# A change to a kernel

A Trainium2 kernel in raw Bass. Each change is traced through the code before it is run; then its result is given, and at the end why.

## The inputs

From the reference program:

~~~python
D_MODEL = 1024
BATCH = 1
SEQ = 256
DEPTH = 2
N_META = 16
ATT_BLOCK = 128
ATT_HEADS = 16
ATT_HEAD_DIM = 64
DN_HEADS = 8
DN_HEAD_DIM = 128
DN_CONV = 4
DN_CHUNK = 64
FFN_DIM = 2816
FFN_CONV = 3
N_ATTN_LAYERS = (DEPTH + 1) // 2
N_DN_LAYERS = DEPTH // 2
ATT_HD = ATT_HEADS * ATT_HEAD_DIM
DN_HD = DN_HEADS * DN_HEAD_DIM
ATT_IN = 4 * ATT_HD + ATT_HEADS
DN_IN = 4 * DN_HD + 2 * DN_HEADS
EPS = 1e-6
NEG = -1e30
N_A = DEPTH // 2
N_B = DEPTH - N_A
H_A = 16
NOPE_A = 64
ROPE_A = 32
V_A = 64
Q_LORA = 768
KV_LORA = 256
WIDTH_A = H_A * V_A
QBLOCK = 128
H_B = 16
HD_B = 64
WIDTH_B = H_B * HD_B
MOBA_BLOCK = 256
MOBA_TOPK = 3
QCHUNK = 8
THETA = 10000.0
LN_EPS = 1e-5
RMS_EPS = 1e-6
ALPHA = (2 * DEPTH) ** 0.25
BETA = (8 * DEPTH) ** (-0.25)
_drawn_inputs = setup_inputs
def setup_inputs(seed=0):
    out = dict(first_inputs(seed))
    for name, value in second_inputs(seed + 1).items():
        if name != "x":
            out[name + "_2"] = value
    return out
def setup_inputs(seed=0):
    import zlib
    import numpy as np
    out = dict(_drawn_inputs(seed))
    spreads = {}
    factors = {'mla_q_norm_2': 8.0, 'mla_kv_norm_2': 8.0}
    for name, (base, spread) in spreads.items():
        noise = np.random.default_rng([zlib.crc32(name.encode()), seed]).standard_normal(out[name].shape)
        drawn = base * np.exp(spread * noise) if base else spread * noise
        out[name] = __import__('jax').numpy.asarray(drawn.astype(out[name].dtype))
    for name, factor in factors.items():
        out[name] = (out[name] * factor).astype(out[name].dtype)
    return out
~~~

## The kernel

This version passes the check below. Parts that the changes do not touch are left out, as marked.

~~~python
from contextlib import ExitStack
import numpy as np
import concourse.bass as bass
from concourse import mybir
F32 = mybir.dt.float32
F32R = mybir.dt.float32r
ALU = mybir.AluOpType
ACT = mybir.ActivationFunctionType
AX = mybir.AxisListType.X
P = 128
D = 1024
KT = D // P
# ... lines 13 to 17 left out
FT = FFN // P
# ... lines 19 to 22 left out
TP = C * NC
PAD = TP - T
SLOTS = 3
LEVELS = 5
BASE = 8
HALF = 16
# ... lines 29 to 34 stand in the diff
LN_EPS = 1e-5
QL, KVL = 6, 2
BLK_A = [(0, META), (META, META + P), (META + P, T)]
BLK_B = [(META, META + P), (META + P, T)]
def tables():
    t = {}
    t["ident"] = np.eye(P)
    t["ones"] = np.ones((P, P))
    t["head_ones"] = np.kron(np.eye(2), np.ones((64, 64)))
# ... lines 44 to 94 left out
    late = np.concatenate([(j == i // BASE * BASE + k) * 1.0 for k in range(1, BASE)], 1)
# ... lines 96 to 98 left out
def table_columns():
    at, where = 0, {}
    for name, a in tables().items():
        where[name] = (a.shape[0], at, a.shape[1])
# ... lines 103 to 108 left out
def param_columns():
    at, where = 0, {}
    for name, n in PARAMS:
        where[name] = (at, n)
# ... lines 113 to 117 left out
STREAM = [("w_forget", "s16", 1), ("w_attn", "attn", PAIRS), ("w_attn_out", "out", 2), ("w_up0", "up", FT // 2),
# ... lines 119 to 121 left out
KIND = {name: kind for name, kind, _ in STREAM}
UNITS = {name: n for name, _, n in STREAM}
NEXT = {a[0]: b[0] for a, b in zip(STREAM, STREAM[1:])}
class Steps:
    def __init__(self, eng, sem):
        self.eng, self.sem, self.base, self.n = eng, sem, 0, 0
# ... lines 128 to 131 left out
    def settle(self, upto=None):
        self.eng.wait_ge(self.sem, self.base + (self.n if upto is None else upto))
    def loop(self, start, stop, per, body):
        before = self.base + self.n
# ... lines 136 to 139 left out
        self.base, self.n = 0, before + (stop - start) * per
def wait(eng, sem, value):
    if not isinstance(value, int) or value > 0:
        eng.wait_ge(sem, value)
def build(nc, x, table, params, w, out):
    tcol, tw = table_columns()
    pcol, pw = param_columns()
    unit0, at = {}, 0
# ... lines 148 to 151 left out
    with ctx:
        def sb(name, shape, rows=P):
            return ctx.enter_context(nc.sbuf_tensor(name, [rows, *shape], F32))
        def sem(name):
            return ctx.enter_context(nc.semaphore(name))
        banks = ctx.enter_context(nc.psum_tensor("banks", [P, 8, 512], F32))
        bank = [banks[:, i, :] for i in range(8)]
# ... lines 159 to 162 left out
        ctx.enter_context(nc.sbuf_tensor("slab", [P, SLAB // 4 + 16], F32))
# ... lines 164 to 182 left out
        x_op, o_op = (x_hi, x_lo), (o_hi, o_lo)
        sq = sb("sq", [SLOTS, T])
        root = sb("root", [T])
        rstd = sb("rstd", [T])
        root2 = sb("root2", [T])
        rstd2 = sb("rstd2", [T])
# ... lines 189 to 196 left out
        ident, ones, head_ones = tb("ident"), tb("ones"), tb("head_ones")
        eps = {"rms": tb("rms_eps"), "rms_row": tb("rms_eps_row"), "ln_row": tb("ln_eps_row")}
        tokens_in = [sem("tokens_in_0"), sem("tokens_in_1")]
        prime_out = sb("prime_out", [1])
        primed = sem("primed")
        s_in, tables_in, mla_in = sem("s_in"), sem("tables_in"), sem("mla_in")
        early = tcol["rot64"][1]
        loaded = [sem(f"chunk{i}_loaded") for i in range(4)]
        hi_done, lo_done, chunk_used = sem("hi_done"), sem("lo_done"), sem("chunk_used")
        xt_ready, xh_ready, x_ready, ones_ready = sem("xt_ready"), sem("xh_ready"), sem("x_ready"), sem("ones_ready")
        act_step, dve_step, pool_step = sem("act_step"), sem("dve_step"), sem("pool_step")
        sq_ready, sq_used = sem("sq_ready"), sem("sq_used")
# ... lines 209 to 214 stand in the diff
        q_sq, k_sq = sb("q_sq", [T]), sb("k_sq", [T])
        t_sin, th = sb("t_sin", [T]), sb("th", [T])
        q_n, k_n = put("q_n", [T]), put("k_n", [T])
        q_h, k_1 = put("q_h", [2 * SEQ]), put("k_1", [SEQ])
        v_s = put("v_s", [3, P])
# ... lines 220 to 231 left out
        put.at = rest
        lat_op = put("lat_hi", [KT, T], dtype=F32R), put("lat_lo", [KT, T], dtype=F32R)
        kr_raw, kr_cos, kr_sin = (put(n, [SEQ]) for n in ("kr_raw", "kr_cos", "kr_sin"))
        q_copied, k_copied = sem("q_copied"), sem("k_copied")
        q_side, k_side = sem("q_side"), sem("k_side")
        qk_root = sem("qk_root")
        q_ready, k_ready, v_ready, gate_ready, th_ready = (sem(n) for n in (
            "q_ready", "k_ready", "v_ready", "gate_ready", "th_ready"))
        vf_ready, vt_done = sem("vf_ready"), sem("vt_done")
        o_ready, lat_ready, lat_hi_ready, lat_t = sem("o_ready"), sem("lat_ready"), sem("lat_hi_ready"), sem("lat_t")
        s_done, s_taken, max_ready, exp_done, p_ready = (sem(n) for n in (
            "s_done", "s_taken", "max_ready", "exp_done", "p_ready"))
        pt_done, pt_taken, o_done, o_taken = (sem(n) for n in ("pt_done", "pt_taken", "o_done", "o_taken"))
        small_done, rows_ready, kr_seen, kr_rot, kr_ready = (sem(n) for n in (
            "small_done", "rows_ready", "kr_seen", "kr_rot", "kr_ready"))
        ln_scaled = sem("ln_scaled")
        z_known, ln_done = sem("z_known"), sem("ln_done")
# ... lines 249 to 251 left out
        prod_ready, hid_hi_ready = sem("prod_ready"), sem("hid_hi_ready")
# ... lines 253 to 256 left out
        put.at = 0
# ... lines 258 to 277 left out
        put_o.at = O_AT
# ... lines 279 to 282 left out
        put_o.at = inv_at
        inv_r = put_o("inv_r", [2, T], dtype=F32R)
        put_x.at = X_AT
# ... lines 286 to 308 left out
        def split_hi(act, name, u, q):
            n, wd = chunk(name, u, q), chunk_width(name, q)
            act.wait_ge(loaded[q], u * 16 + 16 * (unit0[name] + 1))
            if unit0[name] or not isinstance(u, int) or u:
                act.wait_ge(chunk_used, n - 3)
            nc.scalar.activation(w_hi[:, q, 0:wd], raw[:, q, 0:wd], ACT.Copy).then_inc(hi_done, 1)
        def split_lo(dve, name, u, q):
# ... lines 316 to 323 left out
        def weights_here(pe, name, u, q):
            pe.wait_ge(lo_done, chunk(name, u, q) + 1)
        def product(dst, q, w0, src, k, cols, first, last, m_cols=P):
            c0, c1 = cols
            hi, lo = w_hi[:, q, w0:w0 + m_cols], w_lo[:, q, w0:w0 + m_cols]
            nc.tensor.matmul(dst, hi, src[0][:, k, c0:c1], start=first, stop=False)
            nc.tensor.matmul(dst, hi, src[1][:, k, c0:c1], start=False, stop=False)
            return nc.tensor.matmul(dst, lo, src[0][:, k, c0:c1], start=False, stop=last)
        @block.sync
        def _(sp):
            half = KT // 2
            sp.dma_start(h[:, 0:half], x[:, 0:half]).then_inc(tokens_in[0], 16)
            sp.dma_start(tab[:, 0:early], table[:, 0:early]).then_inc(s_in, 16)
            sp.dma_start(par[:], params).then_inc(s_in, 16)
            sp.dma_start(h[:, half:], x[:, half:]).then_inc(tokens_in[1], 16)
            for name, kind, n in STREAM:
                def load(u):
                    w0 = 0
                    for q in range(4):
                        wd = chunk_width(name, q)
                        if unit0[name] or not isinstance(u, int) or u:
                            sp.wait_ge(lo_done, chunk(name, u, q) - 3)
                        sp.dma_start(raw[:, q, 0:wd], w[name][u][:, w0:w0 + wd]).then_inc(loaded[q], 16)
                        w0 += wd
                load(0)
# ... lines 349 to 355 stand in the diff
                    sp.dma_start(k_sq[:, 0:SEQ], table[:, kept + SEQ:kept + 2 * SEQ]).then_inc(mla_in, 16)
                if n > 1:
                    with sp.Fori(1, n) as u:
                        load(u)
            for part in range(0, KT, 2):
                sp.wait_ge(h_ready, 5 * KT + part + 2)
                sp.dma_start(out[:, part:part + 2, :], h[:, part:part + 2, META:T]).then_inc(stored, 16)
            sp.wait_ge(stored, KT // 2 * 16)
# ... lines 364 to 370 stand in the diff
            sq0[name], red_no[name] = tot, n_
            tot += tiles
        sum_order = [n for n, _ in REDUCE[:10]] + ["mean1", "var1", "mean2", "var2"]
        sum_no = {n: i + 1 for i, n in enumerate(sum_order)}
        root_no = {n: i + 1 for i, (n, _) in enumerate(REDUCE)}
        H_AFTER = {"post0": 8, "post1": 16, "post2": 24, "post3": 32, "ln1": 40, "ln2": 48}
        def width(cols):
# ... lines 378 to 385 stand in the diff
            nc.scalar.activation(sq[:, n % SLOTS, cols[0]:cols[1]], src, ACT.Square).then_inc(sq_ready, 1)
        def sum_tile(pe, name, j, tiles, cols, static_j=None, where=7):
            n = sq0[name] + j
            pe.wait_ge(sq_ready, n + 1)
            sj = j if static_j is None else static_j
            first = static_j is None and j == 0
            last = static_j is None and j == tiles - 1
            slot = sj % 2 if name in ("post0", "post1", "post2", "post3") else n % SLOTS
            n_t = width(cols)
            for g in range(GROUPS):
                at = cols[0] + g * n_t
                mm = nc.tensor.matmul(bank[where][ROW * g:ROW * (g + 1), 0:n_t], ones[:, 0:ROW], sq[:, slot, at:at + n_t],
                                      start=first, stop=last)
            mm.then_inc(sq_used, 1)
        def spread_pe(pe, name):
            pe.wait_ge(inverse_done, root_no[name])
# ... lines 402 to 410 stand in the diff
            wait(act, primed, n)
            nc.scalar.activation(prime_out[:], eps["rms"], ACT.Sqrt).then_inc(primed, 1)
        PRIMES = ["pre0", "post0", "post1", "post2", "post3", "lat_q", "var1", "var2"]
        def rms_root(act, name, count, cols, dst, where=7, e="rms_row"):
            act.wait_ge(sq_used, sq0[name] + dict(REDUCE)[name])
            n_t = width(cols)
            nc.scalar.activation(dst[:, 0:n_t], bank[where][:, 0:n_t], ACT.Sqrt,
                                 bias=eps[e], scale=float(ROW * ROW) / count).then_inc(root_done, 1)
        def invert_root(dve, name, cols, src, dst):
            dve.wait_ge(root_done, root_no[name])
            nc.vector.reciprocal(dst[:, 0:width(cols)], src[:, 0:width(cols)]).then_inc(inverse_done, 1)
            dve.wait_ge(spread_done, root_no[name])
        def pre_norm_act(act, name, cols, h_base, between=None):
            for j in range(KT):
                if h_base is None:
                    if j % (KT // 2) == 0:
                        act.wait_ge(tokens_in[j // (KT // 2)], 16)
                else:
                    act.wait_ge(h_ready, h_base + j + 1)
                square(act, h[:, j, cols[0]:cols[1]], name, j, cols)
            if between:
                between()
            rms_root(act, name, D, cols, root, where=3)
            x_split_act(act, m, cols, KT * int(name[3]), (xt_ready, KT * int(name[3])))
        def keep_clock(count, at=0):
            for _ in range(count):
                nc.tensor.matmul(bank[at][:, 0:2 * P], ones_r, fixed_r[:, 0:2 * P], start=True, stop=True)
        def sums_pe(pe, name, tiles, cols, where=3):
            for j in range(tiles):
                sum_tile(pe, name, j, tiles, cols, where=where)
        def x_split_act(act, src, cols, base, ready):
            for j in range(KT):
                act.wait_ge(ready[0], ready[1] + j + 1)
                nc.scalar.activation(x_hi[:, j, cols[0]:cols[1]], src[:, j, cols[0]:cols[1]], ACT.Copy).then_inc(xh_ready, 1)
        def x_split_dve(dve, src, cols, base, j):
            dve.wait_ge(xh_ready, base + j + 1)
            nc.vector.tensor_tensor(x_lo[:, j, cols[0]:cols[1]], src[:, j, cols[0]:cols[1]],
                                    x_hi[:, j, cols[0]:cols[1]].bitcast(F32), ALU.subtract).then_inc(x_ready, 1)
        def pre_norm_dve(dve, st, name, gain, cols):
            invert_root(dve, name, cols, root, rstd)
            base = KT * int(name[3])
            for j in range(KT + 1):
                if j < KT:
                    nc.vector.scalar_tensor_tensor(grouped(m[:, j, cols[0]:cols[1]]), grouped(h[:, j, cols[0]:cols[1]]),
# ... lines 455 to 460 stand in the diff
            marks = []
            for j in range(KT + (4 if name == "post3" else 2)):
                if j < KT:
                    marks.append(st(nc.vector.scalar_tensor_tensor(
                        grouped(m[:, j, c0:c1]), grouped(m[:, j, c0:c1]), gain[:, j:j + 1], spread_of(cols), ALU.mult, ALU.mult)))
                if 2 <= j < KT + 2:
                    st.settle(marks[j - 2])
                    nc.vector.tensor_tensor(h[:, j - 2, c0:c1], h[:, j - 2, c0:c1], m[:, j - 2, c0:c1],
                                            ALU.add).then_inc(h_ready, 1)
                if name == "post3" and j >= 4:
                    x_split_dve(dve, h, cols, X_BASE["post3"], j - 4)
        def out_part(pe, wname, norm, src, cols, first_wait, mean, j, ks):
# ... lines 473 to 479 stand in the diff
                    first_wait(pe, k)
                mm = product(bank[j % 4][:, c0:c1], j % 4, k * P, src, k, cols, k == 0, k == KT - 1)
            if ks[-1] == KT - 1:
                mm.then_inc(chunk_used, 1)
        def out_add(pe, wname, norm, cols, mean, j):
            c0, c1 = cols
            if not mean:
                sum_tile(pe, norm, j, KT, cols)
                return
            pe.wait_ge(z_ready, ZB[wname] + j + 1)
# ... lines 490 to 492 left out
        def tail_pe(pe, f, wname, norm, cols, mean):
# ... lines 494 to 496 left out
            def part(j, k0, k1):
                out_part(pe, wname, norm, o_op, cols, o_wait, mean, j, range(k0, k1))
# ... lines 499 to 527 left out
            add(7)
        def out_pe(pe, wname, norm, src, src_tiles, cols, first_wait, mean=False):
            down = src_tiles == FT
            c0, c1 = cols
            def tile(j, jr):
                if not down:
# ... lines 534 to 540 stand in the diff
                    for t_ in range(chunk_width(wname, q) // P):
                        if isinstance(j, int) and j == 0:
                            first_wait(pe, k)
                        mm = product(bank[4 + jr % 2][:, c0:c1], q, t_ * P, src, k, cols, k == 0, k == src_tiles - 1)
                        k += 1
                    mm.then_inc(chunk_used, 1)
            def add(j, static=None):
                if mean:
                    pe.wait_ge(z_ready, ZB[wname] + j + 1)
# ... lines 550 to 569 left out
        ZB = {"w_mla_out": 0, "w_moba_out": 8}
# ... lines 571 to 574 left out
        def out_splits(eng, split, wname):
            def step(j):
                if KIND[wname] == "down":
                    f_ = following(wname, j)
                    for q in range(4):
                        split(eng, *f_, q)
                elif isinstance(j, int):
                    f_ = following(wname, j // 4)
                    if f_:
                        split(eng, *f_, j % 4)
            return step
        def out_act(act, wname, norm, cols):
            c0, c1 = cols
            split = out_splits(act, split_hi, wname)
            def tile(j, r):
                dst = bank[4 + r if "down" in wname else j % 4]
                if KIND[wname] == "down":
                    split(j)
                refill_first = KIND[wname] != "down" and j < 4
# ... lines 594 to 608 stand in the diff
                tile(KT - 2, 0)
                prime(act, norm)
                tile(KT - 1, 1)
            else:
                for j in range(2, KT):
# ... lines 614 to 623 stand in the diff
            else:
                for j in range(KT):
                    split(j)
        def ln_dve(dve, st, wname, n_ln):
            split = out_splits(dve, split_lo, wname)
            c0, c1 = META, T
            for j in range(KT):
                dve.wait_ge(chunk_used, out_tile_done(wname, j))
                nc.vector.scalar_tensor_tensor(m[:, j, c0:c1], h[:, j, c0:c1], ALPHA, bank[j % 4][:, c0:c1],
                                               ALU.mult, ALU.add).then_inc(z_ready, 1)
# ... lines 634 to 637 left out
            dve.wait_ge(z_ready, ZB[wname] + KT)
            for j in range(KT):
                nc.vector.tensor_tensor(m[:, j, c0:c1], m[:, j, c0:c1], root2[:, c0:c1],
                                        ALU.subtract).then_inc(m_ready, 1)
            invert_root(dve, f"var{n_ln}", (c0, c1), root, rstd)
            dve.wait_ge(m_ready, MB_LN[n_ln] + KT)
            g0 = (n_ln - 1) * KT
            for j in range(KT + 2):
# ... lines 646 to 649 left out
                if j >= 2 and n_ln == 1:
                    dve.wait_ge(h_ready, 4 * KT + j - 1)
                    x_split_dve(dve, h, (c0, c1), X_BASE["ln1"], j - 2)
        MB_LN = {1: 4 * KT, 2: 5 * KT}
        def ln_act(act, wname, n_ln):
            c0, c1 = META, T
            split = out_splits(act, split_hi, wname)
# ... lines 657 to 670 left out
        SCALE = {0: 0.125, 1: 96 ** -0.5, 2: 0.125}
# ... lines 672 to 687 left out
        def pe_project(pe, f, p, aw):
# ... lines 689 to 691 left out
            src = {s: (q, 0, x_op, 0, KT) for q, s in enumerate("qkvg")}
            if f == 1:
                src = {"q": (0, 0, lat_op, 0, QL), "q1": (1, 0, lat_op, 0, QL), "k": (2, 0, lat_op, QL, KVL),
# ... lines 695 to 729 left out
            def values():
                wait(pe, v_ready, g)
                if f != 1:
                    feature("v", bank[2][:, 0:c1 - c0]).then_inc(chunk_used, 1)
                    return
                q, w0, op, t0, n = src["v"]
                weights_here(pe, name, p, q)
                for b, (b0, b1) in enumerate(blocks(f)):
                    dst = bank[2][:, b * P:(b + 1) * P]
                    for k in range(n):
                        hi, lo = (t_[:, t0 + k, b0:b0 + P] for t_ in op)
                        wk = slice(w0 + k * P, w0 + (k + 1) * P)
                        nc.tensor.matmul(dst, hi, w_hi[:, q, wk], start=k == 0, stop=False)
                        nc.tensor.matmul(dst, hi, w_lo[:, q, wk], start=False, stop=False)
                        mm = nc.tensor.matmul(dst, lo, w_hi[:, q, wk], start=False, stop=k == n - 1)
                mm.then_inc(chunk_used, 1)
# ... lines 746 to 761 left out
        def pe_scores(pe, f, p):
# ... lines 763 to 776 left out
            for b, ((q0, q1), (s0, s1)) in enumerate(part):
                for hh in range(2):
                    dst, n = bank[5 - hh][:, s0:s1], s1 - s0
# ... lines 780 to 787 left out
        def pe_transposes(pe, f, p):
            g = p + 8 * f
            sc = s_cols(f)
            for hh in range(2):
                pe.wait_ge(p_ready, 2 * g + hh + 1)
                dst = (bank[6], bank[4])[hh]
# ... lines 794 to 820 left out
        def attention_pe(pe, f):
# ... lines 822 to 824 left out
            def step(p):
                first = isinstance(p, int) and p == 0
                queries, keys, sides, values, gates, turn_values = pe_project(pe, f, p, aw)
# ... lines 828 to 855 left out
        X_BASE = {"pre0": 0, "pre1": 8, "pre2": 16, "pre3": 24, "post3": 32, "ln1": 40}
# ... lines 857 to 870 left out
        def attention_act(act, st, f):
# ... lines 872 to 906 left out
            def exps(p):
                g = p + 8 * f
                for hh in range(2):
                    act.wait_ge(max_ready, 2 * g + hh + 1)
                    bl = list(enumerate(zip(blocks(f), s_cols(f))))
                    for b, ((q0, q1), (s0, s1)) in bl:
                        r = slice(0, q1 - q0)
                        ins = nc.scalar.activation(p_e[r, hh, s0:s1], s_m[r, hh, s0:s1], ACT.Exp, bias=mx[r, hh, b:b + 1],
                                                   scale=SCALE[f], accum_out=rs[r, hh, b:b + 1])
# ... lines 916 to 919 left out
            def pt_copies(p):
                g = p + 8 * f
                for hh in range(2):
                    act.wait_ge(pt_done, 2 * g + hh + 1)
                    src = (bank[6], bank[4])[hh]
# ... lines 925 to 981 left out
            per = 2 * nb + (2 if f == 0 else 0)
# ... lines 983 to 986 left out
        def attention_dve(dve, st, f):
# ... lines 988 to 991 left out
            def maxima(p):
# ... lines 993 to 995 left out
                for hh in range(2):
                    dve.wait_ge(s_done, 2 * g + hh + 1)
                    src = bank[5 - hh]
# ... lines 999 to 1012 left out
            def norm(p, which):
                g = p + 8 * f
                raw, t_, dst, side, ready, bk = {
# ... lines 1016 to 1036 left out
                src, rr = bank[bk][:, 0:n], slice(0, P)
# ... lines 1038 to 1130 left out
            per = 1 + (2 if f == 0 else 0) + 2 * len(sc) + 2 + {0: 2, 1: 0, 2: 4}[f]
# ... lines 1132 to 1139 left out
        bg_split = sem("bg_split")
        def ffn_span(f):
            return (0, T) if f == 0 else (META - CONV_PAST, T)
        def two_products(pe, name, dsts, cols, x_base):
            for k in range(KT):
                pe.wait_ge(x_ready, x_base + k + 1)
                for q, dst in enumerate(dsts):
                    if k == 0:
                        weights_here(pe, name, 0, q)
                    mm = product(dst, q, k * P, x_op, k, cols, k == 0, k == KT - 1)
                    if k == KT - 1:
                        mm.then_inc(chunk_used, 1)
        def ffn_pe(pe, f):
            cols = c0, c1 = ffn_span(f)
            name = f"w_up{f}"
            def unit(u, sides=(0, 1)):
                for r in sides:
                    g = u * 2 + (r + FT * f)
                    if not (isinstance(u, int) and u == 0 and f == 0):
                        pe.wait_ge(conv_done, g - 1)
                    for half in range(2):
                        q = 2 * r + half
                        weights_here(pe, name, u, q)
                        for k in range(KT):
                            mm = product(bank[q][:, c0:c1], q, k * P, x_op, k, cols, k == 0, k == KT - 1)
# ... lines 1165 to 1172 stand in the diff
                pe_.wait_ge(hid_ready, FT * f + k + 1)
            out_pe(pe, f"w_down{f}", f"post{2 * f + 1}", hid_op, FT, (0, T) if f == 0 else (META, T), hid_wait)
        def conv_w(f, j, half, tap):
            cw = pr("ffn_conv").rearrange("p (f j a t) -> p f j a t", f=2, j=FT, a=2)
            return cw[:, f, j, half, tap:tap + 1]
        def ffn_act(act, st, f):
            c0, c1 = ffn_span(f)
            o0 = 0 if f == 0 else META
            def taps(u, r):
                g = u * 2 + (r + FT * f)
                for half, y in ((0, g_y), (1, u_y)):
                    act.wait_ge(chunk_used, chunk(f"w_up{f}", u, 2 * r + half) + 1)
                    if half == 0 and not (isinstance(u, int) and u == 0 and f == 0):
                        act.wait_ge(prod_ready, g - 1)
                    nc.scalar.activation(y[:, r, o0:T], bank[2 * r + half][:, o0:T], ACT.Copy,
                                         scale=conv_w(f, u * 2 + r, half, 2)).then_inc(tap_ready, 1)
            def rest(u, r):
# ... lines 1190 to 1195 left out
                nc.scalar.activation(hid_op[0][:, u * 2 + r, o0:T], hid[:, r, o0:T], ACT.Copy).then_inc(hid_hi_ready, 1)
            def unit(u):
                for r in range(2):
                    taps(u, r)
                    rest(u, r)
# ... lines 1201 to 1205 left out
        def ffn_dve(dve, st, f):
            o0 = 0 if f == 0 else META
            def step(u, r):
# ... lines 1209 to 1211 left out
                for back in (1, 2):
# ... lines 1213 to 1220 left out
                    if back == 1:
                        st.settle()
                split_lo(dve, *following(f"w_up{f}", u), 2 * r)
                split_lo(dve, *following(f"w_up{f}", u), 2 * r + 1)
                dve.wait_ge(hid_hi_ready, g + 1)
                nc.vector.tensor_tensor(hid_op[1][:, j, o0:T], hid[:, r, o0:T], hid_op[0][:, j, o0:T].bitcast(F32),
                                        ALU.subtract).then_inc(hid_ready, 1)
            def unit(u):
                for r in range(2):
                    step(u, r)
# ... lines 1231 to 1237 stand in the diff
                for r in range(2):
                    g = u * 2 + (r + FT * f)
                    pool.wait_ge(gelu_done, g + 1)
                    if not (isinstance(u, int) and u == 0 and f == 0):
                        pool.wait_ge(hid_ready, g - 1)
                    nc.gpsimd.tensor_tensor(hid[:, r, o0:T], g_e[:, r, o0:T], u_y[:, r, o0:T], ALU.mult).then_inc(prod_ready, 1)
            unit(0)
            with pool.Fori(1, FT // 2) as u:
# ... lines 1246 to 1254 left out
        def dn_pe(pe):
            def feature(d, which):
                weights_here(pe, "w_dn", d, which)
                dst = bank[3] if which == 3 else dn_bank(d, which)
                for k in range(KT):
                    mm = product(dst[:, 0:T], which, k * P, x_op, k, (0, T), k == 0, k == KT - 1)
                mm.then_inc(chunk_used, 1)
            def head_sum(d, which):
                pos = d + DNH * which
                pe.wait_ge(dn["sq"], 2 * d + which + 1)
                n_t = width(FULL)
# ... lines 1266 to 1411 left out
            def turn(n):
                pe.wait_ge(dn["d"], n + 1)
                wait(pe, dn["d_in"], n - 1)
                for c in range(NC):
                    cc = slice(c * C, (c + 1) * C)
                    src = d_in if n < DNH else d_tr
# ... lines 1418 to 1440 left out
            def squares(hd):
# ... lines 1442 to 1444 left out
                n_t = width(TAIL)
# ... lines 1446 to 1677 left out
        def dn_dve(dve, st):
# ... lines 1679 to 1733 left out
            def inverses():
                n_t = width(FULL)
# ... lines 1736 to 1858 left out
            n_t = width(TAIL)
# ... lines 1860 to 1898 left out
        def dn_pool(pool):
            pool.wait_ge(chunk_used, chunk("w_dn", DNH - 1, 3) + 1)
            nc.gpsimd.tensor_copy(by_block(inv_b), tb("own_place").unsqueeze(1).to_broadcast([C, DNH * NC, BASE])).then_inc(dn["unit"], 1)
            for n in range(DNH):
# ... lines 1903 to 1905 left out
                split = "p (c b t) -> p c b t"
# ... lines 1907 to 1940 left out
        def latent_act(act, st):
            c0, c1 = META, T
            x_split_act(act, h, (c0, c1), X_BASE["post3"], (h_ready, 3 * KT))
            split = out_splits(act, split_hi, "w_latent")
            def tile(j):
                act.wait_ge(chunk_used, out_tile_done("w_latent", j))
                nc.scalar.activation(m[:, j, c0:c1], bank[j % 2][:, c0:c1], ACT.Copy).then_inc(z_lat, 1)
                name, jj = ("lat_q", j) if j < QL else ("lat_kv", j - QL)
                square(act, bank[j % 2][:, c0:c1], name, jj, (c0, c1))
                split(j)
# ... lines 1951 to 1967 left out
        def latent_dve(dve, st):
            c0, c1 = META, T
            split = out_splits(dve, split_lo, "w_latent")
# ... lines 1971 to 2001 left out
        gains = {"pre0": pr("mix_pre")[:, 0:KT], "post0": pr("mix_post")[:, 0:KT],
                 "pre1": pr("ffn_pre")[:, 0:KT], "post1": pr("ffn_post")[:, 0:KT],
                 "pre2": pr("mix_pre")[:, KT:], "post2": pr("mix_post")[:, KT:],
                 "pre3": pr("ffn_pre")[:, KT:], "post3": pr("ffn_post")[:, KT:]}
        @block.tensor
        def _(pe):
            pe.wait_ge(s_in, 32)
            sums_pe(pe, "pre0", KT, FULL)
            spread_pe(pe, "pre0")
            pe.wait_ge(ones_ready, 2)
# ... lines 2012 to 2032 stand in the diff
            spread_pe(pe, "post2")
            keep_clock(18)
            sums_pe(pe, "pre3", KT, TAIL)
            keep_clock(8)
            spread_pe(pe, "pre3")
            keep_clock(8)
            ffn_pe(pe, 1)
            keep_clock(8)
# ... lines 2041 to 2055 left out
        def _(act):
            st = Steps(act, act_step)
            def constants_and_first_weight():
                act.wait_ge(s_in, 32)
                nc.scalar.activation(ones_r, ones, ACT.Copy).then_inc(ones_ready, 1)
                nc.scalar.activation(sum_gc_r, tb("sum_gc"), ACT.Copy).then_inc(ones_ready, 1)
# ... lines 2062 to 2066 left out
            act.wait_ge(chunk_used, chunk("w_forget", 0, 3) + 1)
            nc.scalar.activation(sp_c[0:16], bank[3][0:16, 0:T], ACT.Identity, bias=pr("b_forget")[0:16]).then_inc(z_known, 1)
            act.wait_ge(z_known, 1)
            st(nc.scalar.activation(sp_a[0:16], sp_c[0:16], ACT.Abs))
            st.settle()
            st(nc.scalar.activation(sp_b[0:16], sp_a[0:16], ACT.Exp, scale=-1.0))
            st.settle()
# ... lines 2074 to 2082 stand in the diff
            latent_act(act, st)
            attention_act(act, st, 1)
            ln_act(act, "w_mla_out", 1)
            attention_act(act, st, 2)
            ln_act(act, "w_moba_out", 2)
        @block.vector
        def _(dve):
            st = Steps(dve, dve_step)
            st(nc.vector.memset(one_row[:], 1.0))
            st(nc.vector.memset(rs[:], 1.0))
            st(nc.vector.memset(mx[:], 0.0))
            st.settle()
            dve.wait_ge(s_in, 32)
            for q in range(4):
                split_lo(dve, "w_forget", 0, q)
# ... lines 2098 to 2113 stand in the diff
            dve.wait_ge(h_ready, 24)
            pre_norm_dve(dve, st, "pre3", gains["pre3"], TAIL)
            ffn_dve(dve, st, 1)
            dve.wait_ge(m_ready, 4 * KT)
            post_norm_dve(dve, st, "post3", gains["post3"], LAST)
            latent_dve(dve, st)
# ... lines 2120 to 2127 left out
        def _(pool):
            ffn_pool(pool, 0)
            pool.wait_ge(chunk_used, chunk("w_down0", KT - 1, 3) + 1)
# ... lines 2131 to 2138 left out
def lay_out(inp):
# ... lines 2140 to 2154 left out
    for f in range(2):
        up, down = inp["ffn_w_up"][f], inp["ffn_w_down"][f]
# ... lines 2157 to 2176 left out
    where, width = param_columns()
    par = np.zeros((P, width), f32)
    def put(name, a, r0=0):
        at, n = where[name]
# ... lines 2181 to 2183 left out
    for name, src in (("mix_pre", "norm_mix_pre"), ("mix_post", "norm_mix_post"), ("ffn_pre", "norm_ffn_pre"),
                      ("ffn_post", "norm_ffn_post"), ("ln_g", "ln_g_2"), ("ln_b", "ln_b_2")):
# ... lines 2186 to 2215 left out
        rows, at, n = table_columns()[0][name]
# ... lines 2217 to 2226 left out
~~~

## The check

Each version is built for the chip and then run in the instruction-level simulator with its race detector on. The run must end, and the outputs must be finite and agree with the reference within bounds. A version can fail by a data race, a semaphore race, a deadlock, NaN or inf, wrong values, a read of memory that it has not written, or a refusal by the build. The simulator fills memory that was never written with NaN and refuses most reads of bytes that still belong to an earlier tile.

## Change 1, to the kernel above

~~~diff
--- before.py
+++ after.py
@@ -29,6 +29,8 @@
 CHUNK = 8 * P
 GROUPS, ROW = 4, 32
 SPREAD_AT = 256
+SPREAD2_AT = 324
+JOINT_AT = 400
 NEG = -1e30
 ALPHA = 4 ** 0.25
 RMS_EPS = 1e-6
@@ -209,6 +211,8 @@
         sum_done, root_done, inverse_done, spread_done = (sem(n) for n in ("sum_done", "root_done", "inverse_done", "spread_done"))
         h_ready, m_ready = sem("h_ready"), sem("m_ready")
         z_ready = sem("z_ready")
+        gsq_ready, e_added, c_times, c_added = (sem(n) for n in ("gsq_ready", "e_added", "c_times", "c_added"))
+        joint_sums, joint_var = sem("joint_sums"), sem("joint_var")
         stored = sem("stored")
         put = Place(0, ARENA)
         q_raw, k_raw = sb("q_raw", [T]), sb("k_raw", [T])
@@ -349,7 +353,7 @@
                 if name == "w_attn":
                     sp.dma_start(tab[:, early:], table[:, early:kept]).then_inc(tables_in, 16)
                 if name == "w_dn_out":
-                    sp.wait_ge(sq_used, 5 * KT)
+                    sp.wait_ge(sq_used, 3 * KT)
                     sp.dma_start(row_from, table[0:C, kept + 2 * SEQ:]).then_inc(dn["from"], 16)
                     sp.wait_ge(dn["ssq"], 2 * DNH)
                     sp.dma_start(q_sq[:, 0:SEQ], table[:, kept:kept + SEQ]).then_inc(mla_in, 16)
@@ -364,7 +368,9 @@
         FULL, TAIL, LAST = (0, T), (META - 4, T), (META, T)
         SPANS = {"pre0": FULL, "post0": FULL, "pre1": FULL, "post1": FULL, "pre2": FULL, "post2": TAIL, "pre3": TAIL, "post3": LAST,
                  "lat_q": LAST, "lat_kv": LAST, "var1": LAST, "var2": LAST}
-        REDUCE = ([(f"pre{i}", KT) if k % 2 == 0 else (f"post{i}", KT) for i in range(4) for k in (0, 1)]
+        JOINED = {"post0": "pre1", "post1": "pre2"}
+        REDUCE = ([(f"pre{i}", 0 if f"pre{i}" in JOINED.values() else KT) if k % 2 == 0 else (f"post{i}", KT)
+                   for i in range(4) for k in (0, 1)]
                   + [("lat_q", QL), ("lat_kv", KVL), ("var1", KT), ("var2", KT)])
         sq0, red_no, tot = {}, {}, 0
         for n_, (name, tiles) in enumerate(REDUCE):
@@ -378,8 +384,8 @@
             return (cols[1] - cols[0]) // GROUPS
         def grouped(ap):
             return ap.rearrange("p (g t) -> p g t", g=GROUPS)
-        def spread_of(cols):
-            return banks[:, 4:8, SPREAD_AT:SPREAD_AT + width(cols)]
+        def spread_of(cols, at=SPREAD_AT):
+            return banks[:, 4:8, at:at + width(cols)]
         def square(act, src, name, j, cols):
             n = sq0[name] + j
             wait(act, sq_used, n - SLOTS + 1)
@@ -402,9 +408,10 @@
             n_t = SPANS[name][1] - SPANS[name][0]
             n_t //= GROUPS
             src = rstd2 if name == "lat_kv" else rstd
+            to = SPREAD2_AT if name in JOINED.values() else SPREAD_AT
             for g in range(GROUPS):
                 r = slice(ROW * g, ROW * (g + 1))
-                mm = nc.tensor.matmul(bank[4 + g][:, SPREAD_AT:SPREAD_AT + n_t], ones[r, :], src[r, 0:n_t], start=True, stop=True)
+                mm = nc.tensor.matmul(bank[4 + g][:, to:to + n_t], ones[r, :], src[r, 0:n_t], start=True, stop=True)
             mm.then_inc(spread_done, 1)
         def prime(act, name):
             n = PRIMES.index(name)
@@ -455,6 +462,98 @@
                                                    gain[:, j:j + 1], spread_of(cols), ALU.mult, ALU.mult).then_inc(xt_ready, 1)
                 if j:
                     x_split_dve(dve, m, cols, base, j - 1)
+            if name == "pre0":
+                n_t = width(cols)
+                st(nc.vector.tensor_tensor(h_var[:, 0:n_t], root[:, 0:n_t], root[:, 0:n_t], ALU.mult))
+        h_var, var_sum = root2, rstd2
+        cross_acc, cross, gsq_acc = q_raw, t_sin, k_raw
+        gsq = (k_sq, q_sq)
+        def gain_at(norm, j):
+            return gains[norm].rearrange("p (j a) -> p j a", a=1)[:, j, 0:1]
+        def banks_read(pe, wname, norm, mean, n):
+            if mean:
+                pe.wait_ge(z_ready, n + ZB[wname])
+            elif norm in JOINED:
+                pe.wait_ge(gsq_ready, n + KT * int(norm[4]))
+            else:
+                pe.wait_ge(sq_ready, n + sq0[norm])
+        def gained_square(act, norm, j, r, dst, cols):
+            c0, c1 = cols
+            stage = int(norm[4])
+            wait(act, e_added, j + ((KT - 1) * stage - 2))
+            to = gsq_acc if isinstance(j, int) and j == 0 else gsq[r]
+            nc.scalar.activation(to[:, c0:c1], dst[:, c0:c1], ACT.Square,
+                                 scale=gain_at(norm, j)).then_inc(gsq_ready, 1)
+        def joint_dve(dve, norm, j, r):
+            stage = int(norm[4])
+            dve.wait_ge(m_ready, j + (KT * stage + 1))
+            if isinstance(j, int) and j == 0:
+                nc.vector.tensor_tensor(cross_acc[:], m[:, j], h[:, j], ALU.mult).then_inc(c_added, 1)
+                return
+            dve.wait_ge(c_added, j + KT * stage)
+            nc.vector.tensor_tensor(cross[:], m[:, j], h[:, j], ALU.mult).then_inc(c_times, 1)
+            dve.wait_ge(gsq_ready, j + (KT * stage + 1))
+            wait(dve, e_added, j + ((KT - 1) * stage - 1))
+            nc.vector.tensor_tensor(gsq_acc[:], gsq_acc[:], gsq[r][:], ALU.add).then_inc(e_added, 1)
+            dve.wait_ge(c_times, j + (KT - 1) * stage)
+            nc.vector.tensor_tensor(cross_acc[:], cross_acc[:], cross[:], ALU.add).then_inc(c_added, 1)
+        def joint_pe(pe, norm):
+            stage = int(norm[4])
+            n_t = width(FULL)
+            for where, src, added, per in ((7, cross_acc, c_added, KT), (6, gsq_acc, e_added, KT - 1)):
+                pe.wait_ge(added, per * (stage + 1))
+                for g in range(GROUPS):
+                    mm = nc.tensor.matmul(bank[where][ROW * g:ROW * (g + 1), JOINT_AT:JOINT_AT + n_t], ones[:, 0:ROW],
+                                          src[:, g * n_t:(g + 1) * n_t], start=True, stop=True)
+            mm.then_inc(joint_sums, 1)
+        def joint_root(act, norm):
+            n_t = width(FULL)
+            act.wait_ge(joint_var, int(norm[4]) + 1)
+            nc.scalar.activation(root[:, 0:n_t], h_var[:, 0:n_t], ACT.Sqrt).then_inc(root_done, 1)
+        def joined_act(act, norm):
+            pre = JOINED[norm]
+            joint_root(act, norm)
+            x_split_act(act, m, FULL, KT * int(pre[3]), (xt_ready, KT * int(pre[3])))
+        def joined_dve(dve, st, norm, late=None):
+            pre, stage, n_t = JOINED[norm], int(norm[4]), width(FULL)
+            base = KT * int(pre[3])
+            dve.wait_ge(root_done, root_no[norm])
+            nc.vector.reciprocal(rstd[:, 0:n_t], root[:, 0:n_t]).then_inc(inverse_done, 1)
+            dve.wait_ge(joint_sums, stage + 1)
+            dve.wait_ge(inverse_done, root_no[norm])
+            c_sum = bank[7][:, JOINT_AT:JOINT_AT + n_t]
+            e_sum = bank[6][:, JOINT_AT:JOINT_AT + n_t]
+            t, r = var_sum[:, 0:n_t], rstd[:, 0:n_t]
+            st(nc.vector.scalar_tensor_tensor(t, e_sum, ROW / 2, r, ALU.mult, ALU.mult))
+            st.settle()
+            st(nc.vector.tensor_tensor(t, t, c_sum, ALU.add))
+            st.settle()
+            st(nc.vector.scalar_tensor_tensor(t, t, 2.0 * ROW ** 3 / D, r, ALU.mult, ALU.mult))
+            st.settle()
+            st(nc.vector.tensor_tensor(t, t, h_var[:, 0:n_t], ALU.add))
+            st.settle()
+            nc.vector.tensor_scalar(h_var[:, 0:n_t], t, eps["rms_row"], None, ALU.max).then_inc(joint_var, 1)
+            dve.wait_ge(spread_done, root_no[norm])
+            marks = []
+            for s in range(KT + 3):
+                if s < KT:
+                    marks.append(st(nc.vector.tensor_tensor(grouped(m[:, s]), grouped(m[:, s]), spread_of(FULL), ALU.mult)))
+                if 1 <= s <= KT:
+                    st.settle(marks[s - 1])
+                    nc.vector.tensor_tensor(h[:, s - 1], h[:, s - 1], m[:, s - 1], ALU.add).then_inc(h_ready, 1)
+                if s >= 3:
+                    x_split_dve(dve, m, FULL, base, s - 3)
+                if s == 1:
+                    dve.wait_ge(root_done, root_no[pre])
+                    nc.vector.reciprocal(rstd[:, 0:n_t], root[:, 0:n_t]).then_inc(inverse_done, 1)
+                if s == 2:
+                    dve.wait_ge(spread_done, root_no[pre])
+                if 2 <= s < KT + 2:
+                    dve.wait_ge(h_ready, KT * stage + s - 1)
+                    nc.vector.scalar_tensor_tensor(grouped(m[:, s - 2]), grouped(h[:, s - 2]), gains[pre][:, s - 2:s - 1],
+                                                   spread_of(FULL, SPREAD2_AT), ALU.mult, ALU.mult).then_inc(xt_ready, 1)
+                if s == 5 and late:
+                    late()
         def post_norm_dve(dve, st, name, gain, cols):
             invert_root(dve, name, cols, root, rstd)
             c0, c1 = cols
@@ -473,7 +572,7 @@
             c0, c1 = cols
             if ks[0] == 0:
                 if j >= 4:
-                    pe.wait_ge(z_ready if mean else sq_ready, (ZB[wname] if mean else sq0[norm]) + j - 3)
+                    banks_read(pe, wname, norm, mean, j - 3)
                 weights_here(pe, wname, j // 4, j % 4)
             for k in ks:
                 if j == 0 and first_wait:
@@ -534,7 +633,7 @@
                     out_part(pe, wname, norm, src, cols, first_wait, mean, j, range(KT))
                     return
                 if jr >= 2 or not isinstance(j, int):
-                    pe.wait_ge(z_ready if mean else sq_ready, (ZB[wname] if mean else sq0[norm]) + j - 1)
+                    banks_read(pe, wname, norm, mean, j - 1)
                 k = 0
                 for q in range(4):
                     weights_here(pe, wname, j, q)
@@ -594,15 +693,27 @@
                 if refill_first:
                     split(j)
                 act.wait_ge(chunk_used, out_tile_done(wname, j))
-                nc.scalar.activation(m[:, j, c0:c1], dst[:, c0:c1], ACT.Copy).then_inc(m_ready, 1)
+                if norm in JOINED:
+                    nc.scalar.activation(m[:, j, c0:c1], dst[:, c0:c1], ACT.Copy, scale=gain_at(norm, j)).then_inc(m_ready, 1)
+                else:
+                    nc.scalar.activation(m[:, j, c0:c1], dst[:, c0:c1], ACT.Copy).then_inc(m_ready, 1)
                 n = j + sq0[norm]
                 wait(act, sq_used, n - 1)
                 nc.scalar.activation(sq[:, r, c0:c1], dst[:, c0:c1], ACT.Square).then_inc(sq_ready, 1)
+                if norm in JOINED:
+                    gained_square(act, norm, j, r, dst, cols)
                 if KIND[wname] != "down" and not refill_first:
+                    if j == KT - 1 and norm in JOINED:
+                        rms_root(act, norm, D, cols, root)
                     split(j)
             tile(0, 0)
             tile(1, 1)
-            if KIND[wname] == "down":
+            if KIND[wname] == "down" and norm in JOINED:
+                for j in range(2, KT):
+                    if j == KT - 1:
+                        prime(act, norm)
+                    tile(j, j % 2)
+            elif KIND[wname] == "down":
                 with act.Fori(1, KT // 2 - 1) as i:
                     for r in range(2):
                         tile(i * 2 + r, r)
@@ -614,10 +725,29 @@
                     if j == KT - 1:
                         prime(act, norm)
                     tile(j, j % 2)
-            rms_root(act, norm, D, cols, root)
-        def out_dve(dve, wname):
+            if KIND[wname] == "down" or norm not in JOINED:
+                rms_root(act, norm, D, cols, root)
+        def out_dve(dve, wname, norm=None):
             split = out_splits(dve, split_lo, wname)
-            if KIND[wname] == "down":
+            if norm and KIND[wname] == "down":
+                for j in range(2):
+                    split(j)
+                    joint_dve(dve, norm, j, j)
+                with dve.Fori(1, KT // 2 - 1) as i:
+                    for r in range(2):
+                        split(i * 2 + r)
+                        joint_dve(dve, norm, i * 2 + r, r)
+                for j in range(KT - 2, KT):
+                    split(j)
+                    joint_dve(dve, norm, j, j % 2)
+            elif norm:
+                for j in range(KT):
+                    if j < 4:
+                        split(j)
+                    joint_dve(dve, norm, j, j % 2)
+                    if 4 <= j < KT - 1:
+                        split(j)
+            elif KIND[wname] == "down":
                 with dve.Fori(0, KT - 1) as j:
                     split(j)
                 split(KT - 1)
@@ -1165,8 +1295,15 @@
                         mm.then_inc(chunk_used, 1)
             if f:
                 pe.wait_ge(conv_done, FT * f)
-            two_products(pe, name, (bank[0][:, c0:c1], bank[1][:, c0:c1]), cols, X_BASE[f"pre{2 * f + 1}"])
-            unit(0, (1,))
+            early = 3 if f == 0 else 2
+            two_products(pe, name, [bank[q][:, c0:c1] for q in range(early)], cols, X_BASE[f"pre{2 * f + 1}"])
+            if early == 2:
+                unit(0, (1,))
+            else:
+                weights_here(pe, name, 0, 3)
+                for k in range(KT):
+                    mm = product(bank[3][:, c0:c1], 3, k * P, x_op, k, cols, k == 0, k == KT - 1)
+                mm.then_inc(chunk_used, 1)
             with pe.Fori(1, FT // 2) as u:
                 unit(u)
             def hid_wait(pe_, k):
@@ -1231,7 +1368,7 @@
             unit(0)
             st.loop(1, FT // 2 - 1, 4, unit)
             unit(FT // 2 - 1)
-            out_dve(dve, f"w_down{f}")
+            out_dve(dve, f"w_down{f}", "post1" if f == 0 else None)
         def ffn_pool(pool, f):
             o0 = 0 if f == 0 else META
             def unit(u):
@@ -2012,21 +2149,21 @@
             small_pe(pe, "w_forget", bank[3][:, 0:T], 16)
             attention_pe(pe, 0)
             tail_pe(pe, 0, "w_attn_out", "post0", FULL, False)
-            keep_clock(8)
+            keep_clock(3)
+            joint_pe(pe, "post0")
+            keep_clock(2)
             spread_pe(pe, "post0")
-            keep_clock(18)
-            sums_pe(pe, "pre1", KT, FULL)
-            keep_clock(8)
+            keep_clock(10)
             spread_pe(pe, "pre1")
-            keep_clock(8)
+            keep_clock(6)
             ffn_pe(pe, 0)
-            keep_clock(8)
+            keep_clock(3)
+            joint_pe(pe, "post1")
+            keep_clock(2)
             spread_pe(pe, "post1")
-            keep_clock(18)
-            sums_pe(pe, "pre2", KT, FULL)
-            keep_clock(8)
+            keep_clock(10)
             spread_pe(pe, "pre2")
-            keep_clock(8)
+            keep_clock(6)
             pe.wait_ge(tables_in, 16)
             dn_pe(pe)
             keep_clock(8)
@@ -2074,9 +2211,9 @@
             nc.scalar.activation(sp_a[0:16], sp_b[0:16], ACT.Ln, bias=ones[0:16, 0:1]).then_inc(ln_done, 1)
             attention_act(act, st, 0)
             out_act(act, "w_attn_out", "post0", FULL)
-            pre_norm_act(act, "pre1", FULL, 0)
+            joined_act(act, "post0")
             ffn_act(act, st, 0)
-            pre_norm_act(act, "pre2", FULL, 8)
+            joined_act(act, "post1")
             dn_act(act, st)
             pre_norm_act(act, "pre3", TAIL, 16)
             ffn_act(act, st, 1)
@@ -2098,16 +2235,10 @@
             pre_norm_dve(dve, st, "pre0", gains["pre0"], FULL)
             small_splits(dve, split_lo, "w_forget")
             attention_dve(dve, st, 0)
-            out_dve(dve, "w_attn_out")
-            dve.wait_ge(m_ready, KT)
-            post_norm_dve(dve, st, "post0", gains["post0"], FULL)
-            dve.wait_ge(h_ready, 8)
-            pre_norm_dve(dve, st, "pre1", gains["pre1"], FULL)
+            out_dve(dve, "w_attn_out", "post0")
+            joined_dve(dve, st, "post0", lambda: out_splits(dve, split_lo, "w_attn_out")(KT - 1))
             ffn_dve(dve, st, 0)
-            dve.wait_ge(m_ready, 2 * KT)
-            post_norm_dve(dve, st, "post1", gains["post1"], FULL)
-            dve.wait_ge(h_ready, 16)
-            pre_norm_dve(dve, st, "pre2", gains["pre2"], FULL)
+            joined_dve(dve, st, "post1")
             dn_dve(dve, st)
             dve.wait_ge(m_ready, 3 * KT)
             post_norm_dve(dve, st, "post2", gains["post2"], TAIL)
~~~

### Trace

1. The hunks, in order.
- Constants: `SPREAD2_AT = 324`, `JOINT_AT = 400` (PSUM columns).
- Six semaphores: `gsq_ready`, `e_added`, `c_times`, `c_added`, `joint_sums`, `joint_var`.
- SP wait before `row_from`: `sq_used` 40 becomes 24.
- `JOINED`; `REDUCE` gives pre1 and pre2 zero tiles, so `sq0` shifts.
- `spread_of` takes a column; `spread_pe` writes pre1/pre2 at 324 in banks 4 to 7.
- `pre_norm_dve` stores `root*root` in `root2`. New helpers use `root2`, `rstd2`, `q_raw`, `k_raw`, `t_sin`, `q_sq`, `k_sq` and banks 6 and 7 at 400.
- `out_part` and `out_pe` wait through `banks_read`.
- `out_act`: gain on the copy, second square, static loop for w_down0, earlier `rms_root`. `out_dve` adds `joint_dve`.
- `ffn_pe`: three interleaved products for f=0, banks 0 to 3.
- PE, ACT and DVE main programs replace post+pre pairs by the joined forms.

2. Columns. T = 16+256 = 272, `width(FULL)` = 68. The ranges are 256..324, 324..392 and 400..468, inside 512 fp32. No byte overlap, and the tile sums use 0..68 of bank 7.

3. Algebra. `ones` sums and the 32-row spread mean root = 32·rms, so `h_var` = 1024·(mean h² + eps). With s = 32r, E·16·r = E·s/2; add C; times 2·32³/1024·r gives 1024/1024·(2sC + s²E). This is 1024 times the change in the mean. `ALU.max` with `rms_row` keeps the root positive. Values are right.

4. `sq0`: pre0 0, post0 8, post1 16, post2 24, pre3 32, post3 40, lat_q 48. Does slot reuse survive? pre3 n=39 uses slot 0, and post3 n=40 takes slot 0 with a wait of only 39. The earlier `rms_root` of pre3 waits `sq_used` 40 on ACT, which closes it. post2 n=31 uses slot 1; pre3 n=34 takes slot 1 after a wait of 32. lat_q n=48 follows post3's root wait of 48. SP's 24 equals pre0+post0+post1; its preceding `load(0)` of w_dn_out already needs `lo_done` of late w_dn chunks, so the smaller number opens nothing visible.

5. `joint_dve` counts. Stage 0, j=0: c_added 1. j=1: c_added ≥1, c_times 1, gsq_ready ≥2, e_added 1, c_added 2. j=7: e_added ≥6, then 7; c_added 8. Stage 1, j=1: e_added ≥7, c_times ≥8, c_added ≥9, all exact. Each `cross` rewrite follows the c_added that consumed it. `gained_square` j=3 waits e_added 1, the consumer of `gsq[1]` at j=1; in stage 1, j=2 waits 7, after the accumulator was used. The DVE Fori gives i=1,2, j=2..5, then 6 and 7.

6. Can the new waits cycle? ACT tile 3 waits e_added 1, from DVE j=1, whose `split(1)` needs ACT's hi split issued before tile 1. PE part 7 waits gsq_ready 4, tile 3 of the same bank 3. For w_down0, PE tile 2 waits 9, tile 0 of stage 1. For w_attn_out, ACT splits chunk 7 after `rms_root`, and DVE does it in `late()` at s=5. `ffn_pe` needs that chunk only after its three products; x tiles 0 to 7 do not depend on PE reaching it. No cycle.

7. Byte ownership in the joined part. `root` is overwritten by `joint_root` only after `joint_var`, after the reciprocal. `rstd` is overwritten at s=1 after `spread_done` for post0. `m[s-2]` is overwritten after `h_ready` s-1, so the add has read it. `q_raw` and `k_raw` are rewritten in stage 1 after DVE waited `joint_sums`. `root2` is first written in pre0; whether left-out attention lines also use it cannot be seen.

8. Operands. `scale=gain_at(...)` is a [P,1] pointer, as in `taps`. Each DVE instruction has at most one PSUM tensor. The joint matmuls write 32 partitions at 0/32/64/96, in closed groups, so a start flag in the same bank clears nothing still accumulating.

9. Are banks kept apart, not only bytes? The Trainium skill's PSUM page says TensorE and VectorE on one bank and one 32-partition quadrant at once collide even at disjoint columns, and asks for guarding by bank. First site, `joint_pe`: it writes bank 7 at 400 after `c_added` 8, while ACT's `rms_root` reads bank 7 at 0..68. c_added 8 follows gsq_ready 8, which ACT issues just before `rms_root`; nothing makes PE wait for `root_done`. DVE still does two 272-column adds in between, so an overlap in time is unlikely, but no order exists.

10. Second site. DVE runs `reciprocal(...).then_inc(inverse_done, 1)` and only then reads `e_sum` (bank 6) and, after a settle, `c_sum` (bank 7). PE after `joint_pe` has `keep_clock(2)` and `spread_pe(pe, "post0")`, whose only wait is `inverse_done`. That may be met already, so PE writes banks 4..7 at 256 on all partitions while DVE reads banks 6 and 7. Nothing orders these.

11. Third site. At s=1 DVE issues the pre1 reciprocal with `inverse_done`. At s=2 the first instruction is `tensor_tensor(grouped(m[:, 2]), grouped(m[:, 2]), spread_of(FULL))`, reading banks 4 to 7, and `dve.wait_ge(spread_done, root_no[pre])` comes after it. PE's `spread_pe(pe, "pre1")` wakes on that `inverse_done` and writes banks 4..7 at 324. If PE has finished `keep_clock(10)`, the write falls directly beside this 272-element read. The same holds for post1/pre2.

12. Did the earlier code allow this? There the pre1 sums went to `where=3`, away from banks 4..7 while DVE still read the post spread, although columns 0..68 of bank 7 were free of its bytes. The next spread came after pre-norm roots that needed every h tile, so all spread reads were finished. The removed `sums_pe` and the `h_ready` waits carried that separation. The change keeps only column separation.

13. `ffn_pe`: banks 0 to 3 are written while DVE reads 4 to 7. Tile 7's reads of bank 3 preceded `joint_root`. `chunk_used` still counts q0, q1, q2, q3. Clean.

14. Weighing. Algebra, counts, slots and bytes close. What stays open is the same-bank access by two engines, first in the post0 join: DVE reads of banks 6/7 against the post0 spread, then the m[2] multiply against the pre1 spread. They are disjoint in bytes, so a byte-only detector would let the version through; one that guards PSUM by bank stops it. The forecast is a PSUM bank conflict, with real doubt on the detector's grain.

Verdict before the run: it fails with a data race (chance of passing: 46 in 100).

### Result

The version failed with a data race.

~~~text
PsumBankConflict: PSUM bank conflict (core 0): PE WRITE(banks) and the earlier Activation READ(banks) both use PSUM bank 7, partitions 0-31, and nothing orders them: the earlier instruction is Activation instruction #265 and engine PE is only synchronized with Activation instructions through #264.
Prior Instruction I-7470 : ACT Activation wait:S[sq_used]>=16 out=[dt.float32@root_set:[[272, 128], [1, 68]]] in=[dt.float32@banks_set+3584:[[4096, 128], [1, 68]], dt.float32@tab_set+529:[[4148, 128], [1, 1]], 1, 0] func=ActivationFunctionType.Sqrt  update:S[root_done]++1
Current Instruction I-1473 :  PE Matmult wait:S[c_added]>=8 out=[dt.float32@banks_set+3984:[[4096, 32], [1, 68]]] in=[dt.float32@q_raw_set:[[272, 128], [1, 68]], dt.float32@tab_set+128:[[4148, 128], [1, 32]]] start_tensor_calc=True stop_tensor_calc=True tile_size=(128, 32) tile_position=(0, 0) 
~~~

## Trying a fix

Step 9 found this: instruction #265 is the `rms_root` that waits `sq_used` 16 and reads bank 7; the PE matmul waiting `c_added` 8 is synchronized only through #264. `joint_pe` must wait `root_done`. Steps 10 and 11 name the same slip twice more; both are mended.

~~~diff
--- before.py
+++ after.py
@@ -406,4 +406,6 @@
         def spread_pe(pe, name):
             pe.wait_ge(inverse_done, root_no[name])
+            if name in JOINED:
+                pe.wait_ge(joint_var, int(name[4]) + 1)
             n_t = SPANS[name][1] - SPANS[name][0]
             n_t //= GROUPS
@@ -499,4 +501,5 @@
             nc.vector.tensor_tensor(cross_acc[:], cross_acc[:], cross[:], ALU.add).then_inc(c_added, 1)
         def joint_pe(pe, norm):
+            pe.wait_ge(root_done, root_no[norm])
             stage = int(norm[4])
             n_t = width(FULL)
@@ -537,4 +540,6 @@
             marks = []
             for s in range(KT + 3):
+                if s == 2:
+                    dve.wait_ge(spread_done, root_no[pre])
                 if s < KT:
                     marks.append(st(nc.vector.tensor_tensor(grouped(m[:, s]), grouped(m[:, s]), spread_of(FULL), ALU.mult)))
@@ -547,6 +552,4 @@
                     dve.wait_ge(root_done, root_no[pre])
                     nc.vector.reciprocal(rstd[:, 0:n_t], root[:, 0:n_t]).then_inc(inverse_done, 1)
-                if s == 2:
-                    dve.wait_ge(spread_done, root_no[pre])
                 if 2 <= s < KT + 2:
                     dve.wait_ge(h_ready, KT * stage + s - 1)
~~~

PE now follows the root read, then `joint_var` after both joint sums are read. DVE lets the second spread finish before its multiply at s=2; its s=1 read precedes the reciprocal in queue order. Each awaited increment is issued without needing the waiting step, so no cycle appears, and no count changes. The remaining risk is a hidden fault in left-out uses of `root2`, `q_raw` or `k_raw`. Chance of passing: 76 in 100.

The patched version passed the check.

The pass confirms that `root_done` closes the reported conflict and that the two other waits break no run; no run tested either alone, and the patched version was not run on a chip. It cures the fault, keeping the joined norms and their columns. It gives up three overlaps: the joint matmuls beside the root read, the post spread beside the variance arithmetic, and DVE's s=2 multiply and add beside the pre spread.

## Why change 1 failed

Two engines' accesses to one PSUM bank and quadrant need an order even at separate columns, as the Trainium skill's PSUM page states. Before the change, PE's next write to that bank was `spread_pe`, whose `inverse_done` follows the root read. A chip has the same hazard: overlapping accesses raise `PSUM_COLLISION` and can corrupt the read. DVE's two adds in between make it a matter of timing.

The trace in hindsight. Step 9 decided it.

Step 14 is false where it ranks "first in the post0 join: DVE reads of banks 6/7 against the post0 spread". The first conflict is step 9's, and that closing list omits it.

The result settles step 14's doubt about "the detector's grain": it guards by bank and quadrant, at disjoint columns.

Steps 10 and 11 name further unordered pairs. No message showed them, since the failing run stopped earlier. The patched version orders both: `spread_pe` waits for `joint_var`, which follows the reads of the two sums, and DVE waits for the second `spread_done` before its multiply at s=2.

Step 7 leaves `root2` open on left-out lines; step 4 rests partly on the unprinted part of `STREAM`. The patched version's pass shows no fault in either.

To carry over. When a change puts a new matmul result into spare columns of a PSUM bank, list every other engine's read or write of that whole bank and quadrant, and check that each is ordered before or after the matmul, including a read issued just after the increment that the matmul waits on.
